# A change to a kernel

A Trainium2 kernel in Tile. Each change is traced through the code before it is run; then its result is given, and at the end why.

## The reference

~~~python
import jax, jax.numpy as jnp
from jax import lax
import numpy as np
D_MODEL = 1024
BATCH = 1
SEQ = 2048
DEPTH = 1
HEAD_DIM = 64
N_HEADS = D_MODEL // HEAD_DIM
N_SB_HEADS = N_HEADS // 2
N_CA_HEADS = N_HEADS - N_SB_HEADS
D_SB = N_SB_HEADS * HEAD_DIM
D_CA = N_CA_HEADS * HEAD_DIM
D_IN = 3 * D_SB + 3 * D_CA
D_FF = 4 * D_MODEL
CHUNK = 64
LEFT_CHUNKS = 8
BAND = (LEFT_CHUNKS + 1) * CHUNK
REL_CLIP = 128
N_REL = 2 * REL_CLIP + 1
Q_BLOCK = 128
EPS = 1e-6
NEG_INF = -1e30
kernel_name = "hybrid_stickbreak_chunkrel_adaln_encoder"
def rmsnorm(x, g):
    xf = x.astype(jnp.float32)
    y = xf * lax.rsqrt(jnp.mean(xf * xf, axis=-1, keepdims=True) + EPS)
    return (y * g.astype(jnp.float32)).astype(x.dtype)
def stick_breaking_attention(q, k, v):
    B, S, H, d = q.shape
    scale = d ** -0.5
    outs = []
    for start in range(0, S, Q_BLOCK):
        end = start + Q_BLOCK
        qb = q[:, start:end]
        kb = k[:, :end]
        vb = v[:, :end]
        z = jnp.einsum('bqhd,bkhd->bhqk', qb, kb).astype(jnp.float32) * scale
        t_idx = start + jnp.arange(Q_BLOCK)[:, None]
        s_idx = jnp.arange(end)[None, :]
        strict = s_idx < t_idx
        log_beta = jax.nn.log_sigmoid(z)
        log_1m_beta = jnp.where(strict, jax.nn.log_sigmoid(-z), 0.0)
        suffix = lax.cumsum(log_1m_beta, axis=3, reverse=True) - log_1m_beta
        w = jnp.where(strict, jnp.exp(log_beta + suffix), 0.0)
        outs.append(jnp.einsum('bhqk,bkhd->bqhd', w.astype(v.dtype), vb))
    return jnp.concatenate(outs, axis=1)
def chunked_relpos_attention(q, k, v, rel_bias):
    B, S, H, d = q.shape
    nc = S // CHUNK
    pad = LEFT_CHUNKS * CHUNK
    kp = jnp.pad(k, ((0, 0), (pad, 0), (0, 0), (0, 0))).reshape(B, nc + LEFT_CHUNKS, CHUNK, H, d)
    vp = jnp.pad(v, ((0, 0), (pad, 0), (0, 0), (0, 0))).reshape(B, nc + LEFT_CHUNKS, CHUNK, H, d)
    k_band = jnp.concatenate([kp[:, i:i + nc] for i in range(LEFT_CHUNKS + 1)], axis=2)
    v_band = jnp.concatenate([vp[:, i:i + nc] for i in range(LEFT_CHUNKS + 1)], axis=2)
    qc = q.reshape(B, nc, CHUNK, H, d)
    s = jnp.einsum('bnqhd,bnkhd->bnhqk', qc, k_band).astype(jnp.float32) * (d ** -0.5)
    qi = jnp.arange(CHUNK)[:, None]
    kj = jnp.arange(BAND)[None, :]
    rel = qi + pad - kj
    rel_idx = jnp.clip(rel, -REL_CLIP, REL_CLIP) + REL_CLIP
    bias = rel_bias[:, rel_idx].astype(jnp.float32)
    s = s + bias[None, None]
    key_pos = jnp.arange(nc)[:, None] * CHUNK + kj - pad
    valid = key_pos >= 0
    s = jnp.where(valid[None, :, None, None, :], s, NEG_INF)
    p = jax.nn.softmax(s, axis=-1)
    out = jnp.einsum('bnhqk,bnkhd->bnqhd', p.astype(v.dtype), v_band)
    return out.reshape(B, S, H, d)
def setup_inputs(seed: int = 0) -> dict:
    key = jax.random.key(seed)
    ks = jax.random.split(key, 16)
    f32 = jnp.float32
    x = jax.random.normal(ks[0], (BATCH, SEQ, D_MODEL), f32)
    c = jax.random.normal(ks[1], (BATCH, D_MODEL), f32)
    g_norm1 = 1.0 + 0.01 * jax.random.normal(ks[2], (DEPTH, D_MODEL), f32)
    w_in = jax.random.normal(ks[3], (DEPTH, D_MODEL, D_IN), f32) * D_MODEL ** -0.5
    g_q = 1.0 + 0.01 * jax.random.normal(ks[4], (DEPTH, HEAD_DIM), f32)
    g_k = 1.0 + 0.01 * jax.random.normal(ks[5], (DEPTH, HEAD_DIM), f32)
    rel_bias = 0.1 * jax.random.normal(ks[6], (DEPTH, N_CA_HEADS, N_REL), f32)
    w_o = jax.random.normal(ks[7], (DEPTH, D_MODEL, D_MODEL), f32) * D_MODEL ** -0.5
    g_norm2 = 1.0 + 0.01 * jax.random.normal(ks[8], (DEPTH, D_MODEL), f32)
    w1 = jax.random.normal(ks[9], (DEPTH, D_MODEL, D_FF), f32) * D_MODEL ** -0.5
    w2 = jax.random.normal(ks[10], (DEPTH, D_FF, D_MODEL), f32) * D_FF ** -0.5
    w_ada = jax.random.normal(ks[11], (DEPTH, D_MODEL, 6 * D_MODEL), f32) * (0.5 * D_MODEL ** -0.5)
    b_ada = 0.01 * jax.random.normal(ks[12], (DEPTH, 6 * D_MODEL), f32)
    return {"x": x, "c": c, "g_norm1": g_norm1, "w_in": w_in, "g_q": g_q, "g_k": g_k,
            "rel_bias": rel_bias, "w_o": w_o, "g_norm2": g_norm2, "w1": w1, "w2": w2,
            "w_ada": w_ada, "b_ada": b_ada}
def reference(x, c, g_norm1, w_in, g_q, g_k, rel_bias, w_o, g_norm2, w1, w2, w_ada, b_ada):
    B, S, D = x.shape
    split_pts = [D_SB, 2 * D_SB, 3 * D_SB, 3 * D_SB + D_CA, 3 * D_SB + 2 * D_CA]
    c_act = jax.nn.silu(c)
    for l in range(DEPTH):
        mod = c_act @ w_ada[l] + b_ada[l]
        sh1, sc1, gt1, sh2, sc2, gt2 = [m[:, None, :] for m in jnp.split(mod, 6, axis=-1)]
        h = rmsnorm(x, g_norm1[l]) * (1.0 + sc1) + sh1
        proj = h @ w_in[l]
        q_sb, k_sb, v_sb, q_ca, k_ca, v_ca = jnp.split(proj, split_pts, axis=-1)
        hs = lambda t, n: t.reshape(B, S, n, HEAD_DIM)
        o_sb = stick_breaking_attention(hs(q_sb, N_SB_HEADS), hs(k_sb, N_SB_HEADS), hs(v_sb, N_SB_HEADS))
        q_ca = rmsnorm(hs(q_ca, N_CA_HEADS), g_q[l])
        k_ca = rmsnorm(hs(k_ca, N_CA_HEADS), g_k[l])
        o_ca = chunked_relpos_attention(q_ca, k_ca, hs(v_ca, N_CA_HEADS), rel_bias[l])
        mixed = jnp.concatenate([o_sb.reshape(B, S, D_SB), o_ca.reshape(B, S, D_CA)], axis=-1)
        x = x + gt1 * (mixed @ w_o[l])
        h = rmsnorm(x, g_norm2[l]) * (1.0 + sc2) + sh2
        x = x + gt2 * (jnp.square(jax.nn.relu(h @ w1[l])) @ w2[l])
    return x
_drawn_inputs = setup_inputs
def setup_inputs(seed=0):
    import zlib
    import numpy as np
    out = dict(_drawn_inputs(seed))
    spreads = {}
    factors = {'g_norm1': 8.0, 'g_q': 8.0, 'g_k': 8.0, 'rel_bias': 8.0, 'g_norm2': 8.0, 'b_ada': 3.443}
    for name, (base, spread) in spreads.items():
        noise = np.random.default_rng([zlib.crc32(name.encode()), seed]).standard_normal(out[name].shape)
        drawn = base * np.exp(spread * noise) if base else spread * noise
        out[name] = __import__('jax').numpy.asarray(drawn.astype(out[name].dtype))
    for name, factor in factors.items():
        out[name] = (out[name] * factor).astype(out[name].dtype)
    return out
~~~

## The kernel

This version passes the check below. Parts that the changes do not touch are left out, as marked.

~~~python
from contextlib import ExitStack
from itertools import product
import concourse.bass as bass
import concourse.tile as tile
from concourse import mybir
from concourse.masks import make_identity
from concourse._compat import with_exitstack
F32 = mybir.dt.float32
F32R = mybir.dt.float32r
BF16 = mybir.dt.bfloat16
AF = mybir.ActivationFunctionType
ALU = mybir.AluOpType
AX = mybir.AxisListType
PSUM = bass.MemoryType.PSUM
DRAM = bass.MemoryType.DRAM
P = 128
S = 2048
# ... lines 18 to 21 left out
KT = D // P
TB = 512
NTB = S // TB
CW = 256
# ... lines 26 to 36 left out
    def add(self, ticks, job):
        self.jobs.append([ticks, job])
# ... lines 39 to 49 left out
def encoder_kernel(ctx, tc, xT, c, g1, g2, w_in, gqk, bias, w_o, w1, w2, w_ada, b_ada, out):
    nc = tc.nc
    act, dve, pool, sp = nc.scalar, nc.vector, nc.gpsimd, nc.sync
    pe = Ordered(tc, nc.tensor)
    osp = Ordered(tc, nc.sync)
    WIN = 640
    cpool = ctx.enter_context(tc.tile_pool(name="cpool", bufs=1))
    dram = ctx.enter_context(tc.tile_pool(name="dram", bufs=1, space=DRAM))
    rp = ctx.enter_context(tc.tile_pool(name="rp", bufs=2))
    rows = {}
    hx = ctx.enter_context(ExitStack())
    hxp = hx.enter_context(tc.tile_pool(name="hxp", bufs=KT))
# ... lines 62 to 67 left out
    scr_x = scratch("scr_x", [P, TB], NTB, KT)
# ... lines 69 to 72 left out
    ident = cpool.tile([P, P], F32, name="ident")
    make_identity(nc, ident)
    identb = cpool.tile([P, P], BF16, name="identb")
    dve.tensor_copy(identb, ident)
# ... lines 77 to 91 left out
    bcol = cpool.tile([P, 6 * KT], F32, name="bcol")
    mod = cpool.tile([P, 6 * KT], F32, name="mod")
    aff = cpool.tile([P, 2, KT], F32, name="aff")
    cols = cpool.tile([P, 184], F32, name="cols")
    pool.memset(cols, 0.0)
    small = {t: [cols[:, 8 * (4 * i + j) : 8 * (4 * i + j) + 1] for j in range(4)] for i, t in enumerate(("m0", "m1", "l", "r"))}
    def column(tag):
        small[tag].append(small[tag].pop(0))
        return small[tag][-1]
    later = Later()
# ... lines 102 to 116 stand in the diff
            x = src(k)
            if k == 0:
                act.activation(acc, x, AF.Square)
                continue
            sq = pl.tile([P, TB], F32, tag="nsq", name=f"nsq{tg}_{k}")
            act.activation(sq, x, AF.Square)
            (eng or dve).tensor_tensor(acc, acc, sq, op=ALU.add)
        return acc
    def norm_rstd(pl, pp, acc, tg, meanwhile=None):
        pv = pp.tile([P, TB], F32, tag="ps", name=f"pv{tg}")
        for i in range(4):
            pe.matmul(pv[:, i : i + 1], acc[:, i * P : (i + 1) * P], ones[:, 0:1], start=True, stop=True)
        v = pl.tile([P, 4], F32, tag="nv", name=f"nv{tg}")
# ... lines 130 to 149 stand in the diff
        hi, lo = dst[k][:, 0, :], dst[k][:, 1, :]
        act.activation(x, x, AF.Identity, scale=a, bias=b)
        split(hi, lo, x)
    def mm3(ps, st_hi, st_lo, mv_hi, mv_lo, first, last, more=False):
        pe.matmul(ps, st_hi, mv_hi, start=first, stop=False, skip_group_check=more)
        pe.matmul(ps, st_hi, mv_lo, start=False, stop=False, skip_group_check=more)
        pe.matmul(ps, st_lo, mv_hi, start=False, stop=last, skip_group_check=more)
    def store_qk(kind, ca, ps, pl, pair, tb, nm, g=None):
        st = pl.tile([P, 2, TB], F32R, tag="st", name=f"st{nm}")
        if g is None:
            split(st[:, 0, :], st[:, 1, :], ps)
        else:
            act.activation(st[:, 0, :], ps, AF.Copy, scale=g)
            dve.scalar_tensor_tensor(st[:, 1, :], ps, g, st[:, 0, :].bitcast(F32), op0=ALU.mult, op1=ALU.subtract)
        at = (ca, tb, pair)
        sp.dma_start(scr_k[at].rearrange("l d t -> d l t") if kind else scr_q[at], st.bitcast(F32))
    def store_v(ca, ps, pl, hf, tb, t2, nm):
        sv = pl.tile([P, 2, 4, 2, HD], F32R, tag="st", name=f"sv{nm}")
        split(sv[:, :, :, 0, :], sv[:, :, :, 1, :], ps.rearrange("p (t h d) -> p t h d", t=2, d=HD))
        sp.dma_start(
# ... lines 170 to 178 stand in the diff
        return xr
    SBQK, CAQK, VALS = (2, 3, 0, 1), (6, 7, 8, 9), (4, 5, 10, 11)
    with ExitStack() as ph:
        adap = ph.enter_context(tc.tile_pool(name="adap", bufs=1))
        adaw = ph.enter_context(tc.tile_pool(name="adaw", bufs=4))
        xp = ph.enter_context(tc.tile_pool(name="xp", bufs=KT + 2))
        np_ = ph.enter_context(tc.tile_pool(name="np_", bufs=2))
        padn = ph.enter_context(tc.tile_pool(name="padn", bufs=1))
        padn.tile([P, 32], F32, tag="pad", name="padn")
# ... lines 188 to 195 stand in the diff
        def ada_column(j, wa):
            m = mod[:, j : j + 1]
            dve.tensor_tensor_reduce(cb, wa, cs, 1.0, bcol[:, j : j + 1], ALU.mult, ALU.add, m)
        behind = Later()
        norms = Later()
        def ada(j, q=sp):
            wa = adaw.tile([P, D], F32, tag="wa", name=f"wa{j}")
            q.dma_start(wa, w_ada[j * P : (j + 1) * P, :])
            behind.add(2, lambda: ada_column(j, wa))
        def affine(which):
            sc = mod[:, (3 * which + 1) * KT : (3 * which + 2) * KT]
            dve.scalar_tensor_tensor(aff[:, which, :], sc, 1.0, gcol[:, which, :], op0=ALU.add, op1=ALU.mult)
        def load_raw(half, piece, q=sp):
            wr = wp.tile([P, KT, CW], F32, tag="wr", name=f"wr{half}_{piece}")
            q.dma_start(wr, w_in[piece])
            return wr
        def load_w(half, piece, q=sp, wr=None):
            if wr is None:
                wr = load_raw(half, piece, q)
# ... lines 215 to 221 stand in the diff
        def keep_w(half, piece, wh, wl):
            if half in (0, 2) and piece not in CAQK:
                for l, w in enumerate((wh, wl)):
                    sp.dma_start(scr_w[piece,][:, :, l, :], w.bitcast(F32))
        def project(piece, tb, ht, wh, wl):
            grp, hf = divmod(piece, 2)
            kind, ca = grp % 3, grp // 3
            nm = f"{piece}_{tb}"
            if not ca and kind < 2:
                for n in range(2):
                    ps = pp.tile([P, TB], F32, tag="ps", name=f"pq{nm}_{n}")
                    cl = slice(n * P, (n + 1) * P)
                    for k in range(KT):
                        mm3(ps, wh[:, k, cl], wl[:, k, cl], ht[k][:, 0, :], ht[k][:, 1, :], k == 0, k == KT - 1)
# ... lines 236 to 240 left out
            for t2 in range(2):
                ps = pp.tile([P, TB], F32, tag="ps", name=f"pt{nm}_{t2}")
                for tt in range(2):
                    tl = slice((2 * t2 + tt) * P, (2 * t2 + tt + 1) * P)
                    for k in range(KT):
                        mm3(
                            ps[:, tt * CW : (tt + 1) * CW], ht[k][:, 0, tl], ht[k][:, 1, tl],
                            wh[:, k, :], wl[:, k, :], k == 0, k == KT - 1,
# ... lines 249 to 253 left out
                sq = np_.tile([P, TB], F32, tag="nsq", name=f"csq{nm}_{t2}")
                act.activation(sq, ps, AF.Square)
                v = np_.tile([P, NH], F32, tag="cv", name=f"cv{nm}_{t2}")
                dve.tensor_reduce(v, sq.rearrange("p (h d) -> p h d", d=HD), axis=AX.X, op=ALU.add)
                dve.tensor_scalar(v, v, 1.0 / HD, EPS, op0=ALU.mult, op1=ALU.add)
                y = np_.tile([P, NH], F32, tag="cy", name=f"cy{nm}_{t2}")
                t = np_.tile([P, NH], F32, tag="ct", name=f"ct{nm}_{t2}")
                rsqrt(y, v, t)
                dve.tensor_tensor(
                    qh[:, 2 * t2 : 2 * t2 + 2, :].rearrange("p t (h d) -> p (t h) d", d=HD),
                    ps.rearrange("p (e d) -> p e d", d=HD),
                    y.unsqueeze(2).to_broadcast([P, NH, HD]),
                    op=ALU.mult,
                )
                if t2 == 1:
                    def turn(n):
                        pt = pp.tile([P, TB], F32, tag="ps", name=f"px{nm}_{n}")
                        for i in range(4):
                            pe.transpose(pt[:, i * P : (i + 1) * P], qh[:, i, n * P : (n + 1) * P], ident)
# ... lines 273 to 278 left out
        def prepare_wo(n):
            raw = stp.tile([P, KT, P], F32, tag="bg", name=f"wo{n}", bufs=2)
            sp.dma_start(raw, w_o[n])
            def rest():
                hi = stp.tile([P, KT, P], F32R, tag="st", name=f"woh{n}")
                lo = stp.tile([P, KT, P], F32R, tag="st", name=f"wol{n}")
                split(hi, lo, raw)
                for l, w in enumerate((hi, lo)):
                    sp.dma_start(scr_wo[n,][:, l, :, :], w.bitcast(F32))
            behind.add(2, rest)
        def prepare_bias(h):
            b = stp.tile([P, WIN], F32, tag="bg", name=f"b{h}", bufs=2)
            sp.dma_start(b, bias[h])
            def rest():
                pool.memset(b[0:HD, WIN - HD :], NEG)
                pool.memset(b[HD:P, 0:HD], NEG)
                sp.dma_start(scr_b[h,], b)
            behind.add(2, rest)
        xts, hts, ws = {}, {}, {}
        def load_x(tb, q=sp):
            xts[tb] = []
            for k in range(KT):
# ... lines 301 to 322 stand in the diff
            hts[tb] = ht
            for k in range(KT):
                norm_apply(0, xts[tb][k], k, ht, np_, f"a{tb}")
        whole = {}
        def h_tile(tb):
            if tb % 2:
                return [hxp.tile([P, 2, TB], F32R, tag="hx", name=f"ht{tb}_{k}") for k in range(KT)]
            whole[tb] = hp.tile([P, KT, 2, TB], F32R, tag="hp", name=f"ht{tb}")
            return [whole[tb][:, k] for k in range(KT)]
        act, dve, pool = (Ordered(tc, e) for e in (act, dve, pool))
# ... lines 333 to 339 left out
        def load_first(k):
            if k % 2 == 0:
                wraw.append(wp.tile([P, 2, 3, CW], F32, tag="wr", name=f"wf{k}"))
# ... lines 343 to 346 left out
        def first_scale(k):
            g = gcol[:, 0, k : k + 1]
            act.activation(aff[:, 0, k : k + 1], mod[:, KT + k : KT + k + 1], AF.Identity, scale=g, bias=g)
        for k in range(2):
            load_first(k)
        acc = norm_sums(np_, lambda k: xts[3][k], "a3")
        act.activation(cg, cb, AF.Sigmoid)
        for i in range(2):
            dve.tensor_tensor(*(t[:, i * TB : (i + 1) * TB] for t in (cs, cg, cb)), op=ALU.mult)
# ... lines 356 to 362 stand in the diff
        wl2 = wp.tile([P, KT, CW], F32R, tag="wl", name="wl0_2")
        ws[2] = (wh2, wl2)
        pss = [pp.tile([P, TB], F32, tag="ps", name=f"pq{p}_3_{n}") for p in first for n in range(2)]
        def first_w(k):
            wr = wraw[k // 2][:, k % 2]
            split(wide[:, k, 0, :, :], wide[:, k, 1, :, :], wr[:, 0:2, :], pool)
            split(wh2[:, k, :], wl2[:, k, :], wr[:, 2, :], pool)
        def first_x(k):
# ... lines 371 to 378 stand in the diff
                load_first(k + 2)
            if k + 1 < KT:
# ... lines 381 to 387 stand in the diff
                first_x(k + 4)
            for m, p in enumerate(first):
                hi, lo = (wh2[:, k], wl2[:, k]) if p == 2 else (wide[:, k, 0, p], wide[:, k, 1, p])
                for n in range(2):
                    cl = slice(n * P, (n + 1) * P)
                    mm3(
                        pss[2 * m + n], hi[:, cl], lo[:, cl], hts[3][k][:, 0, :], hts[3][k][:, 1, :],
                        k == 0, k == KT - 1,
                    )
# ... lines 397 to 422 left out
        for n, (f, p, t) in enumerate(jobs):
            at = keys.index((f, p))
            for key in keys[at : at + 3]:
                if key not in wts and key not in raws:
                    raws[key] = load_raw(*key)
            for key in keys[at : at + (1 if n == 1 else 2)]:
                if key not in wts:
                    wts[key] = load_w(*key, wr=raws[key])
            if (f, p, t) == (0, 3, 2):
                norms.flush()
# ... lines 433 to 436 left out
            if (f, p, t) == (0, 10, 2):
                norms.flush()
# ... lines 439 to 441 left out
            if (f, p, t) == (1, 6, 1):
                norms.flush()
                end_norm(0, h_tile(0))
                sp.dma_start(scr_h, whole[0].bitcast(F32))
            for _ in project(p, t, hts[t], *wts[f, p]):
                behind.tick()
                norms.tick()
# ... lines 449 to 459 left out
    with ExitStack() as ph:
        kp0 = ph.enter_context(tc.tile_pool(name="kp0", bufs=3))
        owp = ph.enter_context(tc.tile_pool(name="owp", bufs=3))
        hx2 = ph.enter_context(tc.tile_pool(name="hx2", bufs=KT // 2))
        xrp = ph.enter_context(tc.tile_pool(name="xrp", bufs=3))
        fp = ph.enter_context(tc.tile_pool(name="fp", bufs=3))
        kp1 = ph.enter_context(tc.tile_pool(name="kp1", bufs=3))
        op = ph.enter_context(tc.tile_pool(name="op", bufs=2))
        pado = ph.enter_context(tc.tile_pool(name="pado", bufs=1))
        pado.tile([P, 80], F32, tag="pad", name="pado")
        zw = ph.enter_context(tc.tile_pool(name="zw", bufs=12))
        wtp = ph.enter_context(tc.tile_pool(name="wtp", bufs=4))
        zp = ph.enter_context(tc.tile_pool(name="zp", bufs=6))
        ppz = ph.enter_context(tc.tile_pool(name="ppz", bufs=4, space=PSUM))
        ppo = ph.enter_context(tc.tile_pool(name="ppo", bufs=2, space=PSUM))
        ppd = ph.enter_context(tc.tile_pool(name="ppd", bufs=2, space=PSUM))
# ... lines 476 to 500 left out
        def finish(u):
# ... lines 502 to 507 left out
            act.copy(tmp[r : r + HD, :], u.acc[q : q + HD, :])
# ... lines 509 to 511 left out
        def keep(u, o):
            os = op.tile([P, 2, TB], F32R, tag="os", name=f"os{u.nm}", bufs=1)
            split(os[:, 0, :], os[:, 1, :], o, pool)
            sp.dma_start(scr_m[u.g, u.ca * 4 + u.h // 2], os.bitcast(F32))
# ... lines 516 to 518 left out
        class Unit:
# ... lines 520 to 524 left out
            def transposes(self, j):
# ... lines 526 to 528 left out
                for qi in range(q0, q1):
                    pe.transpose(wt[:, qi * P : (qi + 1) * P], self.weights(qi, kb), ident)
                self.wt[j] = wt
            def parts(self, j):
# ... lines 533 to 535 left out
                wh = wtp.tile([P, TB], F32R, tag="wth", name=f"wth{nm}")
                wl = wtp.tile([P, TB], F32R, tag="wtl", name=f"wtl{nm}")
                cols = slice(q0 * P, q1 * P)
                split(wh[:, cols], wl[:, cols], wt[:, cols])
                self.wt[j] = (wh, wl, cols, kb)
            def values(self, j):
# ... lines 542 to 544 left out
                wh, wl, cols, kb = self.wt.pop(j)
                end = self.last and j == len(self.blocks) - 1
                pe.matmul(self.acc[:, cols], self.v[:, kb, :], wh[:, cols], start=self.first and j == 0, stop=False)
                pe.matmul(self.acc[:, cols], self.v[:, kb, :], wl[:, cols], start=False, stop=end)
                if end:
                    soon.append(lambda: finish(self))
        class SB(Unit):
# ... lines 552 to 568 left out
            def scores(self, qi):
# ... lines 570 to 573 left out
                qs = slice(qi * P, (qi + 1) * P)
# ... lines 575 to 578 left out
            def soft1(self, qi):
# ... lines 580 to 585 left out
                act.activation(b[:, :n], z[:, :n], AF.Sigmoid, scale=0.125)
                act.activation(z[:, :n], z[:, :n], AF.Sigmoid, scale=-0.125)
                before = ones[:, 0:1] if self.diag else self.carry[qi]
                pool.tensor_copy(pt[:, 0:1], before)
                dve.tensor_tensor_scan(
                    pt[:, 1 : n + 1], z[:, :n], zero.to_broadcast([P, n]), 1.0 if self.diag else before,
                    op0=ALU.mult, op1=ALU.add,
                )
                pool.tensor_tensor(b[:, :n], b[:, :n], pt[:, :n], op=ALU.mult)
# ... lines 595 to 601 left out
        class CA(Unit):
            ca = 1
            def __init__(self, h, g):
                super().__init__(h, g, True, True)
                self.weight = 0.9 * (1 if g < NTB - 1 else 0.55)
                self.nk = min(2 * TB, S - g * TB)
                order = [3] + [kb for kb in (4, 2, 1, 0, 5, 6, 7) if kb < self.nk // P]
                self.blocks = [(kb, max(0, kb - 4), min(4, kb + 1)) for kb in order]
            def load(self):
# ... lines 611 to 614 left out
                sp.dma_start(self.bt, scr_b[h,])
# ... lines 616 to 620 left out
            def scores(self, qi):
                nm = f"{self.nm}_{qi}"
                n, hn = self.size(qi)
                if qi == 0 and n > hn:
                    self.tails = ppz.tile([P, TB], F32, tag="z", name=f"ct{nm}")
                    for i in range(STEPS):
                        t = self.tails[:, i * P : (i + 1) * P]
                        ks = slice(i * P + TB, i * P + WIN)
                        for l in range(2):
                            pe.matmul(t, self.q[:, l, i * P : (i + 1) * P], self.k[:, ks], start=l == 0, stop=l == 1)
                self.z = z = ppz.tile([P, TB], F32, tag="z", name=f"cz{nm}")
                ks = slice(qi * P, qi * P + hn)
                for l in range(2):
                    pe.matmul(z[:, :hn], self.q[:, l, qi * P : (qi + 1) * P], self.k[:, ks], start=l == 0, stop=l == 1)
# ... lines 635 to 657 left out
            def soft2(self, qi):
# ... lines 659 to 663 left out
                act.activation(e[:, :n], self.s[:, :n], AF.Exp, bias=self.m, scale=-1.0, accum_out=l)
                self.ws.append(e)
                def scale():
                    dve.reciprocal(r, l)
                    pool.tensor_tensor(e[:, :n], e[:, :n], r.to_broadcast([P, n]), op=ALU.mult)
                first.append(scale)
# ... lines 670 to 673 left out
        class Filler:
            def __init__(self, make, *x):
                self.tiles = []
                self.gen = make(self, *x)
                self.src = next(self.gen)
            def fetch(self, n):
                while len(self.tiles) < n:
                    pl = (hx2, hxp, hxp)[turn[0] % 3]
                    turn[0] += 1
                    for k in range(len(self.tiles), len(self.tiles) + KT // 2):
                        t = pl.tile([P, 2, TB], F32R, tag="hx", name=f"fx{turn[0]}_{k}")
                        sp.dma_start(t.bitcast(F32), self.src(k))
                        self.tiles.append(t)
            def ahead(self):
                if self.src:
                    self.fetch(KT // 2)
            def moving(self):
                if self.src:
                    self.fetch(KT)
                return self.tiles
        def fill_qkv(self, tb, ht, pieces):
            self.tiles = ht or []
            yield None if ht else lambda k: scr_h[:, k]
            ht = self.moving()
            def load(piece, i):
                w = owp.tile([P, KT // 2, 2, CW], F32R, tag="ow", name=f"fw{tb}_{piece}_{i}")
                sp.dma_start(w.bitcast(F32), scr_w[piece,][:, i * 4 : i * 4 + 4, :, :])
# ... lines 701 to 703 left out
            for n, piece in enumerate(pieces):
                grp, hf = divmod(piece, 2)
                w, nxt = nxt, []
                for j in range(2):
# ... lines 708 to 712 left out
                    for tt in range(last + 1):
                        tl = slice((2 * j + tt) * P, (2 * j + tt + 1) * P)
# ... lines 715 to 734 left out
        def outproj(self, g):
            yield lambda k: scr_m[g, k]
            def load(n):
                w = owp.tile([P, 2, KT, P], F32R, tag="ow", name=f"ow{g}_{n}")
                sp.dma_start(w.bitcast(F32), scr_wo[n,])
# ... lines 740 to 743 left out
            for n in range(KT):
                w, xr = nxt
# ... lines 746 to 756 left out
                yield lambda n=n, ps=ps, xr=xr: finish_row(g, n, ps, xr)
        def finish_row(g, n, ps, xr):
            residual(g, n, ps, xr)
            if g < 2:
                return
            def square():
                sq = rows[g] if n == 0 else op.tile([P, TB], F32, tag="otmp", name=f"sq{g}_{n}")
                act.activation(sq, xr, AF.Square)
                if n:
                    soon.append(lambda: add(sq))
            def add(sq):
                pool.tensor_tensor(rows[g], rows[g], sq, op=ALU.add)
                if n == KT - 1:
                    later.add(3, second)
            def second():
                dg = norm_rstd(op, ppd, rows[g], f"m{g}")
                later.add(5, lambda: third(dg))
            def third(dg):
                pr = ppd.tile([P, TB], F32, tag="ps", name=f"prm{g}")
                for i in range(4):
                    pe.matmul(pr[:, i * P : (i + 1) * P], ones, dg[:, i, :], start=True, stop=True)
                later.add(1, lambda: dve.tensor_copy(rows[g], pr))
# ... lines 779 to 782 left out
        STEPS = 4
# ... lines 784 to 790 left out
        filler = [Filler(fill_qkv, 1, hts[1], (2, 3, 0, 1, 10, 11)), Filler(fill_qkv, 0, None, (2, 3, 0, 1, 4, 5, 10, 11))]
# ... lines 792 to 796 left out
        def fill(part):
# ... lines 798 to 801 left out
            while credit >= 1 and filler and not rest:
                got = next(filler[0].gen, None)
                if got is None:
# ... lines 805 to 816 left out
        def force(f):
# ... lines 818 to 820 left out
            return got is not None
# ... lines 822 to 840 left out
        ldq = sp
        act, dve, pool = (Ordered(tc, e) for e in (act, dve, pool))
        steps = [(u, st) for u in units for st in range(STEPS)]
        units[0].scores(0)
        for i in range(len(steps) + LAG):
# ... lines 846 to 851 left out
            front, fs = steps[i] if i < len(steps) else (None, 0)
            back, bs = steps[i - LAG] if i >= LAG else (None, 0)
# ... lines 854 to 856 left out
            if back is not None:
# ... lines 858 to 861 left out
            if front is not None:
# ... lines 863 to 868 left out
            if front is not None:
# ... lines 870 to 872 left out
            while len(late) > AVLAG:
                value(*late.pop(0))
            if i + 1 < len(steps):
                u, st = steps[i + 1]
                u.scores(st)
            fill(front.weight if front else 0.6)
            later.tick()
        for u, j in late:
            value(u, j)
# ... lines 882 to 889 stand in the diff
    PRODUCTS = (1, 6, 5, 7, 2, 3, 4)
    scr_hid = scratch("scr_hid", [P, 2, TB], 2, 8, NP // 2)
    scr_s = scratch("scr_s", [P, 2, TB], 7, NP // 2)
    with ExitStack() as ph:
        hop = ph.enter_context(tc.tile_pool(name="hop", bufs=1))
        tp = ph.enter_context(tc.tile_pool(name="tp", bufs=7))
        np2 = ph.enter_context(tc.tile_pool(name="np2", bufs=2))
        accp = ph.enter_context(tc.tile_pool(name="accp", bufs=12))
        padm = ph.enter_context(tc.tile_pool(name="padm", bufs=1))
        padm.tile([P, 80], F32, tag="pad", name="padm")
        rawp = ph.enter_context(tc.tile_pool(name="rawp", bufs=8))
        opp = ph.enter_context(tc.tile_pool(name="opp", bufs=8))
        pp = ph.enter_context(tc.tile_pool(name="ppM", bufs=8, space=PSUM))
        def operand(src, nm, eng=None, dst=None):
            o = opp.tile([P, 2, TB], F32R, tag="op", name=f"op{nm}") if dst is None else dst
            split(o[:, 0, :], o[:, 1, :], src, eng)
            return o
# ... lines 907 to 913 left out
        def bank(nm):
            return pp.tile([P, TB], F32, tag="ps", name=f"ps{nm}")
        hops = {}
        def norm2(tb, wait):
            acc = rp.tile([P, TB], F32, tag="r", name=f"r{tb}")
            for k in range(KT):
                x = temp(f"xn{tb}_{k}")
                sp.dma_start(x, scr_x[tb, k])
# ... lines 922 to 924 left out
            def second():
                dg = norm_rstd(np2, pp, acc, f"m{tb}")
                def third():
                    pr = bank(f"r{tb}")
                    for i in range(4):
                        pe.matmul(pr[:, i * P : (i + 1) * P], ones, dg[:, i, :], start=True, stop=True)
                    dve.tensor_copy(acc, pr)
# ... lines 932 to 934 left out
        def right_blocks(mb, k):
            y = {}
            for nm, tb, kk in (("11", 2 * mb + 1, k), ("12", 2 * mb, k), ("21", 2 * mb + 1, k + HK), ("22", 2 * mb, k + HK)):
                t = y[nm] = temp(f"y{mb}_{k}_{nm}")
                sp.dma_start(t, scr_x[tb, kk])
                pool.tensor_tensor(t, t, rows[tb], op=ALU.mult)
                act.activation(t, t, AF.Identity, scale=aff[:, 1, kk : kk + 1], bias=mod[:, 3 * KT + kk : 3 * KT + kk + 1])
            def put(i, src):
                hops[i, k] = hop.tile([P, 2, TB], F32R, tag=f"h{i}_{k}", name=f"h{mb}_{i}_{k}")
                operand(src, "", dst=hops[i, k])
            put(1, y["11"])
            t1 = column_sum(dve, y["11"], y["12"], y["11"], ALU.subtract)
            put(5, t1)
            put(3, y["22"])
            t3 = column_sum(dve, y["12"], y["22"], y["12"], ALU.subtract)
            put(7, t3)
            t2 = column_sum(dve, y["22"], y["22"], t1, ALU.subtract)
            put(6, t2)
            put(2, y["21"])
            put(4, column_sum(dve, y["21"], y["21"], t2, ALU.subtract))
        class Step:
            tiles = frees = 1
            def prepare(self):
                pass
            def run(self):
                pass
        class First(Step):
# ... lines 962 to 971 stand in the diff
                    for s in range(2):
                        d[s] = rawp.tile([P, KT, P], F32, tag="raw", name=f"w1_{self.mb}_{j}_{s}")
                        sp.dma_start(d[s], w1[2 * j + s])
                    self.sums(d)
                return d
            def sums(self, d):
                for s in range(2):
                    d[f"{s + 1}1"] = d[s][:, 0:HK, :].rearrange("p k f -> p (k f)")
                    d[f"{s + 1}2"] = d[s][:, HK:KT, :].rearrange("p k f -> p (k f)")
                s1, s2, s3, s4 = (temp(f"s{self.nm}_{n}") for n in range(4))
                column_sum(pool, s1, d["21"], d["22"], ALU.add)
                column_sum(pool, s2, s1, d["11"], ALU.subtract)
                column_sum(pool, s3, d["11"], d["21"], ALU.subtract)
                column_sum(pool, s4, d["12"], s2, ALU.subtract)
                d["S", 5], d["S", 6], d["S", 7], d["S", 3] = s1, s2, s3, s4
            def run(self):
                d, i, nm = First.pair[self.mb, self.j], self.i, self.nm
                home = {2: 1, 4: 7}.get(i, i)
                if home == i:
                    d["ps", i] = bank(nm)
                ps = d["ps", home]
                for k in range(HK):
                    ks = slice(k * P, (k + 1) * P)
                    h = hops[i, k]
                    first, last = home == i and k == 0, k == HK - 1
                    mm3(ps, self.w[:, 0, ks], self.w[:, 1, ks], h[:, 0, :], h[:, 1, :], first, last, home != i)
                if i == 1:
                    d["u"] = kept(f"u{nm}")
                    act.copy(d["u"], ps)
# ... lines 1001 to 1011 left out
                if i == 3:
                    c12 = self.hidden(column_sum(dve, d["v"], ps, d["v"], ALU.add))
                    t1 = column_sum(dve, kept(f"a{nm}"), c12, d["c11"], ALU.subtract)
                    self.keep(5, t1)
                    d["t2"] = column_sum(dve, kept(f"b{nm}"), d["c22"], t1, ALU.subtract)
                    self.keep(6, d["t2"])
                    self.keep(7, column_sum(dve, c12, d["c22"], c12, ALU.subtract))
                if i == 4:
                    c21 = self.hidden(column_sum(dve, d["u"], ps, d["u"], ALU.add), 2)
                    self.keep(4, column_sum(dve, kept(f"e{nm}"), c21, d["t2"], ALU.subtract))
                    del First.pair[self.mb, self.j]
# ... lines 1023 to 1028 left out
            def keep(self, i, src):
                sp.dma_start(scr_hid[self.mb, i, self.j // 2][:, self.j % 2, :], src)
        def second_sums(j):
            r = [rawp.tile([P, 2, TB], F32, tag="raw", name=f"w2s_{j}_{s}") for s in range(2)]
            for s in range(2):
                sp.dma_start(r[s].rearrange("p r n -> p (r n)"), w2[2 * j + s])
            a11, a21, a12, a22 = r[0][:, 0, :], r[0][:, 1, :], r[1][:, 0, :], r[1][:, 1, :]
            def out(i, a, b, op):
                t = column_sum(dve, temp(f"z{j}_{i}"), a, b, op)
                sp.dma_start(scr_s[i - 1 if i < 7 else 0, j // 2][:, j % 2, :], t)
                return t
            s1 = out(5, a21, a22, ALU.add)
            s2 = out(6, s1, a11, ALU.subtract)
            out(7, a11, a21, ALU.subtract)
            out(3, a12, s2, ALU.subtract)
        class Second(Step):
            tiles = frees = 2
            banks, raws, whole = {}, {}, {}
            def __init__(self, mb, i, j):
                self.mb, self.i, self.j, self.nm = mb, i, j, f"{mb}_{i}_{j}"
            def prepare(self):
                mb, i, j = self.mb, self.i, self.j
                if j % 2 == 0:
                    h = rawp.tile([P, 2, TB], F32, tag="raw", name=f"hr{self.nm}")
                    sp.dma_start(h, scr_hid[mb, i, j // 2])
                    w = rawp.tile([P, 2, TB], F32, tag="raw", name=f"wr{self.nm}")
                    if i in (1, 2, 4):
                        r, s = {1: (0, 0), 2: (0, 1), 4: (1, 1)}[i]
                        for q in range(2):
                            sp.dma_start(w[:, q, :], w2[2 * (j + q) + s][:, r * TB : (r + 1) * TB])
                    else:
                        sp.dma_start(w, scr_s[i - 1 if i < 7 else 0, j // 2])
                    Second.raws[mb, i] = h, w
                h, w = Second.raws[mb, i]
                self.h = operand(h[:, j % 2, :], f"h{self.nm}")
                self.w = operand(w[:, j % 2, :], f"v{self.nm}")
            def run(self):
                mb, i, j = self.mb, self.i, self.j
# ... lines 1067 to 1070 left out
                for n in range(HK):
                    ns = slice(n * P, (n + 1) * P)
# ... lines 1073 to 1079 left out
            def base(self):
                i, d = self.i, Second.whole
                tb = 2 * self.mb + (i in (2, 4))
                for n in range(HK):
                    nn = n + HK * (i in (7, 4))
                    x = d["x", n] = temp(f"x{self.nm}_{n}")
                    sp.dma_start(x, scr_x[tb, nn])
                    u = d[{7: "v", 2: "s", 3: "v", 4: "u"}[i], n]
                    dve.scalar_tensor_tensor(x, u, mod[:, 5 * KT + nn : 5 * KT + nn + 1], x, op0=ALU.mult, op1=ALU.add)
            def out(self, n, ps):
                i, d = self.i, Second.whole
                tb = 2 * self.mb + (i in (2, 4))
                if i == 1:
                    d["s", n] = kept(f"s{self.nm}_{n}")
                    act.copy(d["s", n], ps)
# ... lines 1095 to 1105 left out
                dve.scalar_tensor_tensor(x, ps, mod[:, 5 * KT + nn : 5 * KT + nn + 1], x, op0=ALU.mult, op1=ALU.add)
                sp.dma_start(out[nn * P : (nn + 1) * P, tb * TB : (tb + 1) * TB], x)
        class Mixed(Step):
            parts = {}
            def __init__(self, g, n):
                self.g, self.n = g, n
                self.tiles = 0 if n else KT
                self.frees = KT if n == KT - 1 else 0
            def prepare(self):
                g, n = self.g, self.n
                if n == 0:
                    for k in range(KT):
                        m = Mixed.parts[k] = opp.tile([P, 2, TB], F32R, tag="op", name=f"opm{g}_{k}")
                        sp.dma_start(m.bitcast(F32), scr_m[g, k])
            def load(self):
                g, n = self.g, self.n
                w = [rawp.tile([P, KT, P], F32R, tag="raw", name=f"wo{g}_{n}_{l}") for l in range(2)]
                for l in range(2):
                    sp.dma_start(w[l].bitcast(F32), scr_wo[n,][:, l, :, :])
                self.w = w
            def load_row(self):
                g, n = self.g, self.n
                self.xr = kept(f"xr{g}_{n}")
                sp.dma_start(self.xr, xT[n * P : (n + 1) * P, g * TB : (g + 1) * TB])
            def run(self):
                g, n = self.g, self.n
                w = self.w
                ps = bank(f"o{g}_{n}")
                for k in range(KT):
                    m = Mixed.parts[k]
                    mm3(ps, w[0][:, k, :], w[1][:, k, :], m[:, 0, :], m[:, 1, :], k == 0, k == KT - 1)
                residual(g, n, ps, self.xr)
        steps, jobs = [], {}
        def at(n, job):
# ... lines 1140 to 1146 stand in the diff
                    at(len(steps) + 7 * j + 2, lambda j=j: second_sums(j))
            steps += [First(mb, j, i) for j in range(NP) for i in PRODUCTS]
            if mb:
                at(len(steps) + 20, lambda: norm2(1, 3))
                at(len(steps) + 40, lambda: norm2(0, 3))
                for k in range(HK):
                    at(len(steps) + 60 + 10 * k, lambda k=k: right_blocks(0, k))
            steps += [Second(mb, i, j) for i in PRODUCTS for j in range(NP)]
        ready = used = 0
        ahead = iter(steps)
        nxt = next(ahead)
        for n, s in enumerate(steps):
            while nxt is not None and ready - used + nxt.tiles <= 8:
                nxt.prepare()
                ready += nxt.tiles
                nxt = next(ahead, None)
            for m in range(KT // 2) if n == 0 else (n + 3,):
                if m < KT:
                    steps[m].load()
# ... lines 1166 to 1173 stand in the diff
            used += s.frees
            later.tick()
def _lay_out(i):
    import numpy as np
    rel = np.clip(np.arange(640)[None, :] - np.arange(P)[:, None], -128, 128) + 128
    col = lambda v: v.reshape(-1, P).T
    return {
        "xT": i["x"][0, ::-1].T,
        "c": i["c"][0],
        "g1": col(i["g_norm1"][0]),
# ... lines 1184 to 1193 left out
def kernel(**inputs):
# ... lines 1195 to 1203 left out
    out = nc.dram_tensor("out_0_dram", (D, S), F32, kind="ExternalOutput").ap()
# ... lines 1205 to 1209 left out
~~~

## The check

Each version is built for the chip and then run in the instruction-level simulator with its race detector on. The run must end, and the outputs must be finite and agree with the reference within bounds. A version can fail by a data race, a semaphore race, a deadlock, NaN or inf, wrong values, a read of memory that it has not written, or a refusal by the build. The simulator fills memory that was never written with NaN and refuses most reads of bytes that still belong to an earlier tile. Tile gives a tile its slot at its first write; tiles of one tag take their slots in the order in which the code first writes them, while other ready work may be reordered; a deadlock over slots is found when the kernel is built.

## Change 1, to the kernel above

~~~diff
--- before.py
+++ after.py
@@ -102,15 +102,13 @@
     def split(hi, lo, src, lo_eng=None):
         act.copy(hi, src)
         (lo_eng or dve).tensor_tensor(lo, src, hi.bitcast(F32), op=ALU.subtract)
-    def rsqrt(y, v, t, meanwhile=None):
+    def rsqrt(y, v, t):
         n = v.shape[-1]
         pool.tensor_tensor(y, v, mhalf[:, :n], op=ALU.pow)
-        if meanwhile:
-            meanwhile()
-        dve.tensor_tensor(t, y, y, op=ALU.mult)
-        dve.tensor_tensor(t, t, v, op=ALU.mult)
-        dve.tensor_scalar(t, t, -0.5, 1.5, op0=ALU.mult, op1=ALU.add)
-        dve.tensor_tensor(y, y, t, op=ALU.mult)
+        pool.tensor_tensor(t, y, y, op=ALU.mult)
+        pool.tensor_tensor(t, t, v, op=ALU.mult)
+        pool.tensor_scalar(t, t, -0.5, 1.5, op0=ALU.mult, op1=ALU.add)
+        pool.tensor_tensor(y, y, t, op=ALU.mult)
     def norm_sums(pl, src, tg, eng=None):
         acc = pl.tile([P, TB], F32, tag="nsa", name=f"nsa{tg}")
         for k in range(KT):
@@ -130,20 +128,19 @@
         dve.tensor_scalar(v, pv[:, 0:4], 1.0 / D, EPS, op0=ALU.mult, op1=ALU.add)
         y = pl.tile([P, 4], F32, tag="ny", name=f"ny{tg}")
         t = pl.tile([P, 4], F32, tag="nt", name=f"nt{tg}")
-        rsqrt(y, v, t, meanwhile)
+        rsqrt(y, v, t)
+        if meanwhile:
+            meanwhile()
         dg = pl.tile([P, 4, P], F32, tag="ndg", name=f"ndg{tg}", bufs=1)
-        for i in range(4):
-            dve.tensor_scalar_mul(dg[:, i, :], ident, y[:, i : i + 1])
+        dve.tensor_tensor(
+            dg, ident.unsqueeze(1).to_broadcast([P, 4, P]), y.unsqueeze(2).to_broadcast([P, 4, P]), op=ALU.mult
+        )
         return dg
-    def norm_spread(pl, pp, dg, tg, copy=True):
+    def norm_spread(pp, dg, tg):
         pr = pp.tile([P, TB], F32, tag="ps", name=f"pr{tg}")
         for i in range(4):
             pe.matmul(pr[:, i * P : (i + 1) * P], ones, dg[:, i, :], start=True, stop=True)
-        if not copy:
-            return pr
-        r = pl.tile([P, TB], F32, tag="nsa", name=f"nr{tg}")
-        dve.tensor_copy(r, pr)
-        return r
+        return pr
     def norm_apply(which, x, k, dst, pl, tg):
         j = 3 * which * KT + k
         a, b = aff[:, which, k : k + 1], mod[:, j : j + 1]
@@ -170,9 +167,10 @@
             scr_v[ca, tb, hf][t2 * 2 * P : (t2 + 1) * 2 * P].rearrange("(t p) h e -> p t (h e)", p=P),
             sv.rearrange("p t h l d -> p t (h l d)").bitcast(F32),
         )
+    stores = [sp]
     def residual(g, n, ps, xr):
         dve.scalar_tensor_tensor(xr, ps, mod[:, 2 * KT + n : 2 * KT + n + 1], xr, op0=ALU.mult, op1=ALU.add)
-        sp.dma_start(scr_x[g, n], xr)
+        stores[0].dma_start(scr_x[g, n], xr)
     def load_residual(g, n, pl):
         xr = pl.tile([P, TB], F32, tag="xr", name=f"xr{g}_{n}")
         sp.dma_start(xr, xT[n * P : (n + 1) * P, g * TB : (g + 1) * TB])
@@ -188,8 +186,8 @@
         stp = ph.enter_context(tc.tile_pool(name="stp", bufs=4))
         hp = ph.enter_context(tc.tile_pool(name="hp", bufs=1))
         wp = ph.enter_context(tc.tile_pool(name="wp", bufs=2))
+        ppc = ph.enter_context(tc.tile_pool(name="ppC", bufs=1, space=PSUM))
         pp = ph.enter_context(tc.tile_pool(name="ppA", bufs=6, space=PSUM))
-        ppc = ph.enter_context(tc.tile_pool(name="ppC", bufs=1, space=PSUM))
         cb = adap.tile([P, D], F32, name="cb")
         cg = adap.tile([P, D], F32, name="cg")
         cs = ppc.tile([P, D], F32, name="cs")
@@ -215,7 +213,9 @@
             wh = wp.tile([P, KT, CW], F32R, tag="wh", name=f"wh{half}_{piece}")
             wl = wp.tile([P, KT, CW], F32R, tag="wl", name=f"wl{half}_{piece}")
             for k in (slice(0, KT // 2), slice(KT // 2, KT)):
-                split(wh[:, k], wl[:, k], wr[:, k], pool)
+                act.copy(wh[:, k], wr[:, k])
+                for q in (slice(k.start, k.start + 2), slice(k.start + 2, k.stop)):
+                    pool.tensor_tensor(wl[:, q], wr[:, q], wh[:, q].bitcast(F32), op=ALU.subtract)
             if q is sp:
                 keep_w(half, piece, wh, wl)
             return wh, wl
@@ -301,22 +301,15 @@
                 xt = xp.tile([P, TB], F32, tag="xt", name=f"xt{tb}_{k}")
                 q.dma_start(xt, xT[k * P : (k + 1) * P, tb * TB : (tb + 1) * TB])
                 xts[tb].append(xt)
-        rts = {}
         def start_norm(tb, wait=3):
             tg = f"a{tb}"
             acc = norm_sums(np_, lambda k: xts[tb][k], tg)
             def second():
                 dg = norm_rstd(np_, pp, acc, tg)
                 def third():
-                    rts[tb] = norm_spread(np_, pp, dg, tg, tb != 2)
-                    def scale(ks):
-                        for k in ks:
-                            (dve if tb == 2 else pool).tensor_tensor(xts[tb][k], xts[tb][k], rts[tb], op=ALU.mult)
-                    if tb == 2:
-                        scale(range(KT))
-                    else:
-                        for i in range(4):
-                            norms.add(i, lambda ks=(2 * i, 2 * i + 1): scale(ks))
+                    r = norm_spread(pp, dg, tg)
+                    for x in xts[tb]:
+                        dve.tensor_tensor(x, x, r, op=ALU.mult)
                 norms.add(3 if wait > 3 else min(2, wait), third)
             norms.add(wait, second)
         def end_norm(tb, ht):
@@ -356,7 +349,10 @@
         dg = norm_rstd(np_, pp, acc, "a3", lambda: ada_column(KT, adas[KT]))
         ada_column(0, adas[0])
         first_scale(0)
-        r3 = norm_spread(np_, pp, dg, "a3")
+        p3 = norm_spread(pp, dg, "a3")
+        dve.tensor_tensor(xts[3][0], xts[3][0], p3, op=ALU.mult)
+        r3 = np_.tile([P, TB], F32, tag="nsa", name="r3")
+        dve.tensor_copy(r3, p3)
         hts[3] = h_tile(3)
         wide = hp.tile([P, KT, 2, 2, CW], F32R, tag="hp", name="wide")
         wh2 = wp.tile([P, KT, CW], F32R, tag="wh", name="wh0_2")
@@ -371,8 +367,9 @@
             x = xts[3][k]
             (dve if k < 2 else pool).tensor_tensor(x, x, r3, op=ALU.mult)
         first_w(0)
+        norm_apply(0, xts[3][0], 0, hts[3], np_, "a3")
         first_w(1)
-        for k in range(4):
+        for k in range(1, 4):
             first_x(k)
         for k in range(KT):
             if k + 2 < KT:
@@ -381,7 +378,8 @@
                 for j in (KT + k + 1, k + 1):
                     ada_column(j, adas[j])
                 first_scale(k + 1)
-            norm_apply(0, xts[3][k], k, hts[3], np_, "a3")
+            if k:
+                norm_apply(0, xts[3][k], k, hts[3], np_, "a3")
             if k + 2 < KT:
                 first_w(k + 2)
             if k + 4 < KT:
@@ -882,8 +880,10 @@
         while soon:
             soon.pop(0)()
         later.flush()
+        act, dve, pool = nc.scalar, nc.vector, nc.gpsimd
+        stores[0] = act
         drain()
-        act, dve, pool = nc.scalar, nc.vector, nc.gpsimd
+        stores[0] = sp
     hx.close()
     NP = DFF // P // 2
     HK = KT // 2
@@ -962,10 +962,14 @@
             pair = {}
             def __init__(self, mb, j, i):
                 self.mb, self.j, self.i, self.nm = mb, j, i, f"{mb}_{j}_{i}"
-            def prepare(self):
+                if mb and j == 0 and i in PRODUCTS[:3]:
+                    self.tiles = self.frees = 0
+            def prepare(self, home=None):
+                if (home is None) != (self.tiles > 0):
+                    return
                 d, j, i = self.fetch(), self.j, self.i
                 src = {1: d["11"], 2: d["12"], 4: d["22"]}.get(i)
-                self.w = operand(d["S", i] if src is None else src, f"w{self.nm}")
+                self.w = operand(d["S", i] if src is None else src, f"w{self.nm}", dst=home)
             def fetch(self):
                 d, j = First.pair.setdefault((self.mb, self.j), {}), self.j
                 if not d:
@@ -1140,7 +1144,7 @@
             jobs.setdefault(n, []).append(job)
         steps += [Mixed(0, n) for n in range(KT)]
         for k in range(HK):
-            at(k, lambda k=k: right_blocks(1, k))
+            at((0, 1, 3, 5)[k], lambda k=k: right_blocks(1, k))
         for mb in (1, 0):
             if mb:
                 for j in range(NP):
@@ -1166,8 +1170,11 @@
             for m in (0, 1) if n == 0 else (n + 1,):
                 if m < KT:
                     steps[m].load_row()
-            if n == KT - 2:
+            if n == KT - 3:
                 steps[KT].fetch()
+            if n in (KT - 2, KT - 1):
+                for m in range(*((0, 2) if n < KT - 1 else (2, 3))):
+                    steps[KT + m].prepare(rawp.tile([P, 2, TB], F32R, tag="raw", name=f"opr{m}"))
             for job in jobs.get(n, ()):
                 job()
             s.run()
~~~

### Trace

1. The hunks in order:
   - `rsqrt`: the refinement ops move from DVE to Pool and `meanwhile` goes (tags nv, ny, nt; cv, cy, ct).
   - `norm_rstd` and `norm_spread`: one broadcast multiply writes `dg`; the spread returns its PSUM tile.
   - `residual`: its store goes through `stores[0]`.
   - Pools ppC and ppA swap order (2 + 6 banks).
   - `load_w`: one `act.copy` per half, with two Pool subtracts over `wl[:, q]`.
   - `start_norm`: `third` scales all eight x tiles on DVE from PSUM.
   - First norm: `p3` multiplies x0 and is copied to `r3`; `norm_apply` of k=0 moves forward.
   - End of phase two: plain engines before `drain()`, with stores on act.
   - `First`: three steps get tiles 0 and a `home` in tag raw.
   - Jobs and `fetch` move (steps 0, 1, 3, 5; KT-3).

2. `rsqrt` on Pool. In `norm_rstd`, `v`, `y` and `t` come from `pl.tile`, and in `project` from `np_`. All are SBUF, so the ban on GpSimd touching PSUM is not met. The PSUM tile `pv` is read by `dve.tensor_scalar(v, pv[:, 0:4], ...)`, which stays on DVE. `v` is [P,4] or [P,NH], and `mhalf[:, :n]` is as before. Nothing fails here.

3. `dg`: `ident.unsqueeze(1)` broadcasts to [128,4,128], and `y.unsqueeze(2)` broadcasts [128,4,1] to the same shape. Element (p,i,j) is ident[p,j]*y[p,i], which is what the four scalar multiplies gave. Both inputs start at partition 0.

4. `norm_spread(pp, dg, tg)` returns PSUM. Does its reader take two PSUM inputs? `dve.tensor_tensor(x, x, r, op=ALU.mult)` has one in SBUF and one in PSUM, within the Trainium skill's PSUM rule of at most one PSUM tensor input for VectorE. In the first norm, `p3` is read by the x0 multiply and the copy to `r3`. The six `pss` tiles fill all six ppA slots, and one of them waits for those two DVE reads, neither of which depends on `pss`. The slot is freed.

5. x0 order: `norm_apply(0, xts[3][0], 0, hts[3], ...)` runs after `first_scale(0)`, `ada_column(0, ...)` and `hts[3] = h_tile(3)`. Column, affine and destination all exist. Then `first_x` covers 1, 2, 3, and k+4 gives 4 to 7; `if k:` skips the second application of 0. Each tile is scaled once and applied once.

6. `load_w`. The signature is `def load_w(half, piece, q=sp, wr=None)`. With k = slice(0,4), q runs over slice(0,2) and slice(2,4); with k = slice(4,8), over slice(4,6) and slice(6,8). The eight k rows of `wl` are covered, each after the copy of its half of `wh`. What does the parameter `q` hold after the loop? The inner statement is `for q in (slice(k.start, k.start + 2), slice(k.start + 2, k.stop))`, in the same function scope, so it rebinds the parameter. On exit q is slice(6,8).

7. The next line is `if q is sp:` followed by `keep_w(half, piece, wh, wl)`. A slice is never `sp`, so the call is never made for any piece. Before the change `q` kept its default in `wts[key] = load_w(*key, wr=raws[key])`, and the call was made. Inside, `keep_w` does `sp.dma_start(scr_w[piece,][:, :, l, :], w.bitcast(F32))` for half 0 or 2 and pieces outside CAQK. Both writes are lost for every such piece that goes through `load_w` with the default `q`.

8. Is `scr_w` read? `fill_qkv` loads `sp.dma_start(w.bitcast(F32), scr_w[piece,][:, i * 4 : i * 4 + 4, :, :])`. The fillers list pieces (2, 3, 0, 1, 10, 11) for block 1 and (2, 3, 0, 1, 4, 5, 10, 11) for block 0. Could another writer exist? Pieces 0, 1 and 2 are split through `wide`, `wh2` and `wl2`, and no printed line names the call that saves them. Pieces 3 and 10 are named as keys of half 0 in the job loop (`(0, 3, 2)`, `(0, 10, 2)`), whose weights come from `load_w`; the only printed writer of their scratch is `keep_w`. Thus `scr_w[10,]` holds nothing when the first filler loads it. The DRAM bytes were never written, and this happens on every schedule.

9. `stores[0] = act` is a DMA on the activation queue, which may issue one; the later read of `scr_x` is of a tracked tile. The plain engines drop only added order. The body of `drain` is left out.

10. Raw slots: at n=5, Mixed 5, 6 and 7 hold six and `fetch` takes two, eight in all. At n=6, `opr0` and `opr1` take Mixed 5's pair; at n=7, `opr2` takes one of Mixed 6's. PE frees these without needing any later raw tile.

11. Temp slots (tp, 7): at n=5, `fetch` writes s1 to s4, and `right_blocks(1, 3)` wants four more, eight in total. Does the eighth, y22, wait in a cycle? It can take s2's slot once step 9's operand has read s2. That operand needs only Mixed 5's raw slot, not y22. No cycle closes.

12. `prepare` guard: for tiles 0 and home None, True != False returns. With a home, False != False goes on. For ordinary steps, True != True is False and it goes on. At n=8 the look-ahead prepares steps 11 to 18, eight operand tiles, after the Mixed parts free theirs.

13. Weighing: the slot questions close, and the engine moves are legal. The rebound `q` is certain and is met at the first filler's loads, before any output is formed. If the unwritten bytes were let through they would be NaN, but the read itself comes first. The forecast is that the version will fail on a read of scratch memory that was never written.

Verdict before the run: it reads memory that it has not written, or goes out of bounds (chance of passing: 3 in 100).

### Result

The version produced NaN or inf.

~~~text
NonfiniteError: scr_w2_212 has 262144 nan elements, 100%
~~~

## Trying a fix

Steps 6 and 7 found it. The 262144 NaN elements of `scr_w2_212` match one `fill_qkv` load, 128 x 4 x 2 x 256; the 2 is likely piece 2, first in the filler list. A repair must leave the parameter `q` intact, so the inner loop needs another name.

~~~diff
--- before.py
+++ after.py
@@ -215,6 +215,6 @@
             for k in (slice(0, KT // 2), slice(KT // 2, KT)):
                 act.copy(wh[:, k], wr[:, k])
-                for q in (slice(k.start, k.start + 2), slice(k.start + 2, k.stop)):
-                    pool.tensor_tensor(wl[:, q], wr[:, q], wh[:, q].bitcast(F32), op=ALU.subtract)
+                for ks in (slice(k.start, k.start + 2), slice(k.start + 2, k.stop)):
+                    pool.tensor_tensor(wl[:, ks], wr[:, ks], wh[:, ks].bitcast(F32), op=ALU.subtract)
             if q is sp:
                 keep_w(half, piece, wh, wl)
~~~

With `ks` as the loop name, `q is sp` again tests the queue that was passed, and `keep_w` stores both halves of the weights before the fillers load them. The two half-row subtracts stay. The restored stores keep `wh` and `wl` slots longer, as in the passing kernel. The remaining risk is a later fault, in the moved Mixed and First steps or in `drain`, that the NaN hid; steps 9 to 12 speak against one. Chance of passing: 88 in 100.

The patched version passed the check.

The pass confirms that the lost stores were the only fault this check reports; the patched version was not run on a chip. The patch cures the fault: it renames one loop variable, adds no order and gives up no part of the change, both Pool subtracts per half included. Reading the 2 in the name as piece 2 rests on left-out lines. No hunk was tested alone, and no printed line shows the slip elsewhere.

## Why change 1 failed

The rule is Python's: a `for` target inside a function is an ordinary local name, so it overwrites a parameter of that name and keeps its last value after the loop. Before the change the only loop in the printed part of `load_w` used `k`, and nothing rebound `q` ahead of `if q is sp:`.

A chip would be harmed too (not run). By the code, the matmuls of the filler would take whatever the DRAM scratch held as weights.

The trace in hindsight. The forecast missed the reported kind of failure, although the trace reached the true cause. Steps 6 and 7 decided it, and they hold.

Step 13 is false at "the read itself comes first", taken as a report of unwritten memory ahead of the NaN: the run reported a `NonfiniteError`, so the NaN fill was what showed, not a report of an unwritten read. The same step had named that branch, "they would be NaN", and set it aside.

Step 8 left the saving of piece 2 open. The failing run makes it likely that this was lost too, and the patched version's pass agrees with that. Step 11 rests on the left-out body of `temp`, and step 9 left `drain` unread; the patched version's pass shows no fault there in the check and leaves the chip's behaviour unsettled.

To carry over. When an edit adds a loop inside a function, compare the loop variable with the parameters and other local names that are read after the loop; here a reused `q` silently turned off a store. Where a DRAM scratch then goes unwritten, this check may report its NaN fill rather than a read of unwritten memory.
